# A change to a kernel

A Trainium2 kernel in raw Bass. Each change is traced through the code before it is run; then its result is given, and at the end why.

## The inputs

From the reference program:

~~~python
D_MODEL = 2048
BATCH = 1
SEQ = 256
DEPTH = 1
CHUNK = 64
D_MIX = D_MODEL
D_A = D_MIX // 2
D_B = D_MIX // 4
D_C = D_MIX - D_A - D_B
CONV_A = 3
GMLP_BLOCK = 128
HEADS_B = 4
HEAD_DIM_B = D_B // HEADS_B
CONV_C = 31
D_IN = 3 * D_A + 2 * D_B + 2 * D_C
N_EXPERTS = 32
N_GROUPS = 8
EXPERTS_PER_GROUP = N_EXPERTS // N_GROUPS
TOP_K = 2
D_EXPERT = D_MODEL // 4
MOE_BLOCK = 256
LN_EPS = 1e-5
DEEPNORM_ALPHA = (2 * DEPTH) ** 0.25
DEEPNORM_BETA = (8 * DEPTH) ** -0.25
kernel_name = "hybrid_conv_gmlp_conformer_grouped_moe_deepnorm"
_drawn_inputs = setup_inputs
def setup_inputs(seed: int = 0) -> dict:
    key = jax.random.key(seed)
    ks = jax.random.split(key, 24)
    L, D, E, F = DEPTH, D_MODEL, N_EXPERTS, D_EXPERT
    nrm = lambda k, shape, scale: jax.random.normal(k, shape, jnp.float32) * scale
    return {
        "x": nrm(ks[0], (BATCH, SEQ, D), 1.0),
        "ln_in_g": 1.0 + nrm(ks[1], (D,), 0.02),
        "ln_in_b": nrm(ks[2], (D,), 0.02),
        "w_in": nrm(ks[3], (L, D, D_IN), D ** -0.5),
        "conv_a": nrm(ks[4], (L, CONV_A, D_A), CONV_A ** -0.5),
        "gate_ws": nrm(ks[5], (L, HEADS_B, GMLP_BLOCK, GMLP_BLOCK), GMLP_BLOCK ** -0.5),
        "gate_bs": 1.0 + nrm(ks[6], (L, HEADS_B, GMLP_BLOCK), 0.1),
        "ln_v_g": 1.0 + nrm(ks[7], (L, D_B), 0.02),
        "ln_v_b": nrm(ks[8], (L, D_B), 0.02),
        "conv_c": nrm(ks[9], (L, CONV_C, D_C), CONV_C ** -0.5),
        "conv_c_b": nrm(ks[10], (L, D_C), 0.02),
        "ln_c_g": 1.0 + nrm(ks[11], (L, D_C), 0.02),
        "ln_c_b": nrm(ks[12], (L, D_C), 0.02),
        "w_out": nrm(ks[13], (L, D_MIX, D), DEEPNORM_BETA * D_MIX ** -0.5),
        "ln1_g": 1.0 + nrm(ks[14], (L, D), 0.02),
        "ln1_b": nrm(ks[15], (L, D), 0.02),
        "w_router": nrm(ks[16], (D, E), D ** -0.5),
        "b_router": nrm(ks[17], (E,), 0.01),
        "w1": nrm(ks[18], (L, E, D, F), D ** -0.5),
        "w3": nrm(ks[19], (L, E, D, F), D ** -0.5),
        "w2": nrm(ks[20], (L, E, F, D), DEEPNORM_BETA * F ** -0.5),
        "ln2_g": 1.0 + nrm(ks[21], (L, D), 0.02),
        "ln2_b": nrm(ks[22], (L, D), 0.02),
    }
def setup_inputs(seed=0):
    import zlib
    import numpy as np
    out = dict(_drawn_inputs(seed))
    spreads = {}
    factors = {'ln_v_g': 8.0,
     'ln_v_b': 14.447,
     'conv_c_b': 3.38,
     'ln_c_g': 13.762,
     'ln_c_b': 8.0,
     'ln2_g': 7.641,
     'ln2_b': 7.818}
    for name, (base, spread) in spreads.items():
        noise = np.random.default_rng([zlib.crc32(name.encode()), seed]).standard_normal(out[name].shape)
        drawn = base * np.exp(spread * noise) if base else spread * noise
        out[name] = __import__('jax').numpy.asarray(drawn.astype(out[name].dtype))
    for name, factor in factors.items():
        out[name] = (out[name] * factor).astype(out[name].dtype)
    return out
~~~

## The kernel

This version passes the check below. Parts that the changes do not touch are left out, as marked.

~~~python
from contextlib import ExitStack
import concourse.bass as bass
from concourse import mybir
P = 128
F32 = mybir.dt.float32
F32R = mybir.dt.float32r
I32 = mybir.dt.int32
ALU = mybir.AluOpType
ACT = mybir.ActivationFunctionType
AX_X = mybir.AxisListType.X
EPS = 1e-5
ALPHA = 2.0 ** 0.25
FAR = 1e30
def hybrid_layer(nc, x, ln_in_g, ln_in_b, w_in, conv_a, gate_ws, gate_bs, ln_v_g, ln_v_b,
                 conv_c, conv_c_b, ln_c_g, ln_c_b, w_out, ln1_g, ln1_b, w_router, b_router,
                 w1, w3, w2, ln2_g, ln2_b, out):
    _, SEQ, D = x.shape
    TT = SEQ // P
    KT = D // P
    TAPS_A, D_A = conv_a.shape[1:]
    TAPS_C, D_C = conv_c.shape[1:]
# ... lines 22 to 27 left out
    CW = 512
    CT = CW // P
    NG, GE = 8, 4
    CAP = 64
    BLOCKS = SEQ // CAP
    PAIRS = E // 2
    NC = D // CW
    N_IN = w_in.shape[2] // CW
# ... lines 36 to 52 left out
    UNITS = KT // UNIT
    U_LEN = UNIT * CW
    UNIT_FLOATS = 2 * U_LEN
    assert UNIT_FLOATS == HALF * CW == TT * D
# ... lines 57 to 59 left out
    GROUPS = KT // 4
# ... lines 61 to 68 left out
    with ExitStack() as ctx:
        def sb(name, shape, dt=F32):
            return ctx.enter_context(nc.sbuf_tensor(name, shape, dt))
        def sem(name):
            return ctx.enter_context(nc.semaphore(name))
# ... lines 74 to 79 left out
        area_a = sb("area_a", [P, TT, D])
        area_b = sb("area_b", [P, TT, D])
        c_at = aligned()
        area_c = sb("area_c", [P, KT, SEQ])
        d_at = aligned()
        area_d = sb("area_d", [P, KT, SEQ])
        area_g = sb("area_g", [P, 2, D])
# ... lines 87 to 93 left out
        APART = (c_at - low_at) // (4 * SEQ)
        assert APART * 4 * SEQ == c_at - low_at
        in_both = nc.alloc_sbuf_tensor_at("in_both", [P, APART + KT, SEQ], F32R, offset=low_at)
        in_part = [in_both[:, APART:APART + KT, :], in_both[:, 0:KT, :]]
        assert raw_bytes + 4 * (U_LEN * SPLITS + KT * SEQ) <= 4 * 5 * UNIT_FLOATS
# ... lines 99 to 101 left out
        flat_a = area_a[:].rearrange("p t d -> p (t d)")
        flat_g = area_g[:].rearrange("p t d -> p (t d)")
        def quarter(flat, n):
            return flat[:, n * CT * SEQ:(n + 1) * CT * SEQ]
# ... lines 106 to 115 left out
        for parts, width in ((CT, PAD_C + SEQ), (CT, PAD_A + SEQ), (1, CW), (CT, ROWS), (HEADS, BLK), (HEADS, BLK),
# ... lines 117 to 129 left out
        before = sb("before", [P, P])
# ... lines 131 to 137 left out
        rstd = sb("rstd", [P, TT, 4])
        v_stats = sb("v_stats", [P, TT, 6])
        c_rstd = sb("c_rstd", [P, 2, SEQ])
# ... lines 141 to 146 left out
        flat_d = area_d[:].rearrange("p k s -> p (k s)")
# ... lines 148 to 165 left out
        LAST_COLS = slice((NC - 1) * CW, NC * CW)
        scaled_row = c_rstd[:].rearrange("p r s -> p (r s)")
        gathered = area_c[:].rearrange("p k s -> p (k s)")[:, 0:KT * P].rearrange("p (k s) -> p k s", k=KT)
        hidden_t_2 = area_c[:].rearrange("p k s -> p (k s)")[:, KT * P:KT * P + CW].rearrange("p (f s) -> p f s", f=FT)
        one_hot_t_2 = nc.alloc_sbuf_tensor_at("one_hot_t_2", [P, TT, P], F32R, offset=c_at + 4 * (KT * P + CW))
        s_brt = sem("router_shift_loaded")
        s_rt, s_g2, s_gain = sem("router_weights_loaded"), sem("ln2_rows_loaded"), sem("gain_loaded")
        s_x = [sem(f"x_loaded{t}") for t in range(TT)]
        s_small, s_ws, s_g, s_vrow, s_out = (
            sem(n) for n in ("rows_loaded", "ws_loaded", "ln_rows_loaded", "v_rows_loaded", "stored"))
        raw_loaded = [sem(f"raw_unit_loaded{i}") for i in range(UNITS)]
        s_ln, ln_turned, ln_chan_ready = sem("ln_rows_loaded_small"), sem("ln_rows_turned"), sem("ln_chan_ready")
        h_cm_ready = [sem(f"h_channel_major_ready{i}") for i in range(2)]
        in_low_pool = sem("in_low_pool_ready")
        loaded = [sem(f"expert_half_loaded{i}") for i in range(PLACES)]
# ... lines 181 to 187 left out
        normed_pool = sem("last_input_half_normed")
        in_high, in_low = sem("in_high_ready"), sem("in_low_ready")
        consts = sem("consts_ready")
# ... lines 191 to 196 left out
        scale_ready, normed, stats_done = sem("norm_scale_ready"), sem("normed"), sem("stats_done")
# ... lines 198 to 220 left out
        last_normed, last_turned, last_scaled, last_back, last_out = (
            sem(f"last_columns_{name}") for name in ("normed", "turned", "scaled", "turned_back", "out"))
# ... lines 223 to 240 left out
        ln2_scale, ln2_shift = ln2_slot[:, 0:D], ln2_slot[:, D:2 * D]
        def quarter_of(m, r):
            if m == HELD[1]:
                return flat_a[:, r * D:(r + 1) * D]
            if m == HELD[0]:
                return (flat_d[:, 0:D], area_c[:].rearrange("p k s -> p (k s)")[:, KT * P:KT * P + D])[r]
            return slots[slot_of(m)][:, r * D:(r + 1) * D]
# ... lines 248 to 252 left out
        def wide_psum(n):
            banks = psum[:, WIDE[n]:WIDE[n] + CT, :]
            return banks[:, :, 0:SEQ], banks[:, :, SEQ:2 * SEQ]
        def channel_psum(n):
            return chunk_psum(n).rearrange("p b (c s) -> p (b c) s", s=SEQ)
        def spread(row):
            return row.partition_broadcast(P)
        def group_of(g, t):
            half, r = divmod(g, 2)
            rows_of = area_a[:, t, half * D // 2:(half + 1) * D // 2].rearrange("p (s k) -> p k s", s=P)
            return (area_b[:, t, g * CW:(g + 1) * CW].rearrange("p (k s) -> p k s", k=UNIT),
                    rows_of[:, r * UNIT:(r + 1) * UNIT])
        block = ctx.enter_context(nc.Block())
# ... lines 266 to 272 stand in the diff
                part, i = divmod(j, 2)
                return (w1, w3, w2)[part // 2][0, 2 * pair + i].rearrange("(h p r) d -> h p (r d)", h=2, p=P)[part % 2]
            def load_small():
                sp.dma_start(rows[0:TAPS_C, :], conv_c[0]).then_inc(s_small, 16)
# ... lines 277 to 292 left out
            def load_quarter(m, r):
                sp.dma_start(quarter_of(m, r), half_matrix(m % STEP_UNITS, m // STEP_UNITS)[:, r * D:(r + 1) * D]).then_inc(
# ... lines 295 to 331 left out
            for freed, quarters in ((UNITS - 3, ((3, 0), (HELD[0], 0))), (UNITS - 2, ((3, 1), (6, 0), (6, 1))),
                                    (UNITS - 1, ((4, 0), (5, 0))), (UNITS, ((4, 1), (5, 1), (7, 0), (HELD[0], 1)))):
                sp.wait_ge(units_done, N_UNITS - UNITS + freed)
                for m, r in quarters:
# ... lines 336 to 342 stand in the diff
            N_HALVES = PAIRS * STEP_UNITS
            in_turn = [m for m in range(SPLIT_FILLS + PLACES) if m not in HELD]
            for i in range(PLACES, in_turn.index(SPLIT_FILLS), 2):
                held = in_turn[i - PLACES]
# ... lines 347 to 364 left out
            def load_pair(m, j, pair):
                for r in range(2):
                    for i in range(2):
                        sp.dma_start(quarter_of(m + i, r), half_matrix(j + i, pair)[:, r * D:(r + 1) * D]).then_inc(
# ... lines 369 to 387 left out
            def load_ln2_rows():
                for r, src in enumerate((ln2_g[0], ln2_b[0])):
                    sp.dma_start(ln2_slot[:, r * D:(r + 1) * D], spread(src)).then_inc(s_g2, 16)
# ... lines 391 to 407 left out
            for h in range(2):
                for t in range(TT):
# ... lines 410 to 412 left out
                    cols = slice(h * D // 2, (h + 1) * D // 2)
                    sp.dma_start(out[0, t * P:(t + 1) * P, cols], area_b[:, t, cols]).then_inc(s_out, 16)
            sp.wait_ge(s_out, 16 * 2 * TT)
        @block.gpsimd
        def _(pool):
            nc.gpsimd.memset(ones[:], 1.0).then_inc(consts, 1)
            nc.gpsimd.memset(mean_w[:], 1.0 / D_C).then_inc(consts, 1)
            pool.wait_ge(consts, 1)
            nc.gpsimd.affine_select(out=ident[:], in_=ones[:], compare_op=ALU.is_equal, fill=0.0, base=0,
                                    pattern=[[-1, P]], channel_multiplier=1).then_inc(consts, 1)
            nc.gpsimd.affine_select(out=before[:], in_=ones[:], compare_op=ALU.is_gt, fill=0.0, base=0,
                                    pattern=[[1, P]], channel_multiplier=-1).then_inc(consts, 1)
            nc.gpsimd.iota(slot_no[:], pattern=[[0, 2 * TT], [1, CAP]], base=1, channel_multiplier=0,
                           allow_small_or_imprecise_dtypes=True).then_inc(consts, 1)
            nc.gpsimd.iota(group_key[:], pattern=[[0, TT], [-1, NG]], base=NG, channel_multiplier=0,
                           allow_small_or_imprecise_dtypes=True).then_inc(consts, 1)
            nc.gpsimd.memset(glu[:, :, 0:PAD_C], 0.0).then_inc(consts, 1)
# ... lines 430 to 459 stand in the diff
                                          area_b[:, t, k * P:(k + 1) * P], ident[:])
                    mm.then_inc(extra_ready, 1)
            pe.wait_ge(s_ln, 16 * 2)
            pe.transpose(psum[:, 7, 0:2 * KT], ln_rows, ident[0:2 * KT, 0:2 * KT]).then_inc(ln_turned, 1)
            def keep_clock(n, bank):
# ... lines 465 to 476 stand in the diff
                return w_high[u % SPLITS], w_low[u % UNITS]
            def wide_channels(n, after):
                for q in range(UNITS):
                    high, low = unit(UNITS * n + q)
                    for k in range(UNIT):
                        kk = UNIT * q + k
                        for c in range(CT):
                            chan_cols = slice(c * P, (c + 1) * P)
# ... lines 485 to 488 left out
                            mm = pe.matmul(bank[:, 0:SEQ], low[:, k, chan_cols], in_part[0][:, kk, :], start=False,
# ... lines 490 to 493 left out
            def channels(n, after=()):
# ... lines 495 to 508 left out
                for q in range(UNITS):
                    if n == 0 and q == 0:
                        w = w_high[0], w_low[0]
                        pe.wait_ge(first_high, 1)
                        pe.wait_ge(first_low, 1)
                    else:
# ... lines 515 to 521 stand in the diff
                        if n == 0 and kk == UNIT // 2:
                            unit(0)
                        for c in range(CT):
                            for a, b in PRODUCTS:
                                mm = pe.matmul(o[:, c, :], w[a][:, k, c * P:(c + 1) * P], in_part[b][:, kk, :],
# ... lines 527 to 531 left out
            def tokens(n, after=()):
# ... lines 533 to 536 left out
                for q in range(UNITS):
                    w = unit(UNITS * n + q)
                    if n == N_IN:
                        pe.wait_ge(in_high, TT * KT // 4 + (1 if q == 0 else UNITS))
                        pe.wait_ge(in_low, GROUPS + (1 if q == 0 else UNITS))
# ... lines 542 to 545 left out
                    for k, t in order:
                        kk = UNIT * q + k
                        for a, b in PRODUCTS:
                            mm = pe.matmul(o[:, t, :], in_part[a][:, kk, t * P:(t + 1) * P], w[b][:, k, :],
# ... lines 550 to 568 left out
            tokens(2)
# ... lines 570 to 572 left out
            z = psum[:, 4:6, :].rearrange("p b (h s) -> p (b h) s", s=SEQ)
# ... lines 574 to 581 left out
            def mean_c():
                pe.wait_ge(drained[0], 3)
                pe.wait_ge(c_summed, 1)
                pe.matmul(psum[:, 6, 0:SEQ], mean_w[:], tile_sums[:, 0, 0:SEQ], start=True, stop=True).then_inc(c_mean, 1)
            def variance_c():
                pe.wait_ge(c_sq, 1)
                pe.matmul(psum[:, 7, 0:SEQ], mean_w[:], tile_sums[:, 2, 0:SEQ], start=True, stop=True).then_inc(c_var, 1)
# ... lines 589 to 593 left out
            def turn_sums(c):
# ... lines 595 to 600 left out
                for t in range(TT):
# ... lines 602 to 607 left out
                    for j in range(CT):
                        at = c * CW + j * P
                        mm = pe.transpose(psum[:, 6 + t, j * P:(j + 1) * P], area_a[:, t, at:at + P], ident[:])
                    mm.then_inc(r_turned, 1)
            def logits_part(c):
# ... lines 613 to 615 left out
                for j in range(CT):
                    mm = pe.matmul(psum[j * E:(j + 1) * E, 4, 0:SEQ], w_scaled[:, CT * c + j, :],
                                   area_d[:, CT * c + j, :], start=c == 0, stop=c == NC - 2, skip_group_check=True)
# ... lines 619 to 627 left out
            def logits_rest():
                for t in range(TT):
                    pe.wait_ge(r_kept, TT * (NC - 1) + t + 1)
                    for k in range(KT - CT, KT):
                        mm = pe.matmul(psum[:, 5, t * E:(t + 1) * E], area_d[:, k, t * P:(t + 1) * P],
# ... lines 633 to 643 left out
            tokens(N_IN)
            tokens(N_IN + 1, {1: [(turn_sums, 0)]})
            tokens(N_IN + 2, {1: [(turn_sums, 1)], 2: [(logits_part, 0)]})
            tokens(N_IN + 3, {0: [(logits_part, 1)], 1: [(turn_sums, 2)], 2: [(logits_part, 2)]})
# ... lines 648 to 650 left out
            keep_clock(7, 4)
# ... lines 652 to 657 left out
            def gather(it, b, g):
                for j in range(4):
                    for t in range(TT):
                        mm = pe.matmul(psum[:, 2 + g % 2, j * P:(j + 1) * P],
                                       area_b[:, t, (4 * g + j) * P:(4 * g + j + 1) * P],
# ... lines 663 to 675 left out
            def arrived_again(i2, n):
# ... lines 677 to 681 left out
                return [[slots[one % SLOTS][:, r * D:(r + 1) * D] for r in range(2)] for one in pair]
# ... lines 683 to 693 left out
            def combine_apart(it, c):
# ... lines 695 to 699 left out
                if last:
                    for t in range(TT):
                        pe.matmul(psum[:, 2 + t, :], ident[:], area_a[:, t, LAST_COLS], start=True, stop=False)
# ... lines 703 to 759 left out
            def hidden_rows(f, halves):
                w = [half[f % 2].rearrange("p (c d) -> p c d", c=NC) for half in halves]
# ... lines 762 to 789 left out
            def last_rows(f, c, halves, signal):
                pe.wait_ge(signal[f], 16 * 2)
                for i in range(2):
                    mm = pe.matmul(psum[i * CAP:(i + 1) * CAP, 4 + c, :], hidden_t_2[:, f, i * CAP:(i + 1) * CAP],
                                   halves[i], start=f == 0, stop=f == FT - 1)
# ... lines 795 to 798 left out
            def last_two_steps():
# ... lines 800 to 843 left out
                for f in range(FT):
                    if f == FT - 1:
                        combine_apart(b, 2)
                    last_rows(f, 3, [narrow[1][:, i, f, :] for i in range(2)], s_tail)
# ... lines 848 to 854 stand in the diff
            last_two_steps()
            pe.wait_ge(flag_ready, 1)
            more = pe.value_load(overflow[0:1, 0:1], min_val=0, max_val=1)
            with pe.If(more > 0):
# ... lines 859 to 878 left out
                pe.wait_ge(last_scaled, t + 1)
                turn_columns(last_nt[:, t, :], 6 + t, last_back)
        @block.scalar
        def _(act):
# ... lines 883 to 894 stand in the diff
                    act.activation(dst, src, ACT.Identity,
                                   scale=rstd[:, t, 2:3], bias=rstd[:, t, 3:4]).then_inc(normed, 1)
            def bring_table(n, function):
                act.activation(table_scratch[:, n:n + 1], ones[:, 0:1], function)
# ... lines 899 to 903 left out
            def input_plain(g):
                t, k = divmod(4 * g, KT)
                act.wait_ge(extra_ready, g + 1)
                for j in range(4):
                    ins = act.activation(area_d[:, k + j, t * P:(t + 1) * P], psum[:, TURN_BANK[g], j * P:(j + 1) * P],
                                         ACT.Identity, scale=ln_chan[:, 0, k + j:k + j + 1],
                                         bias=ln_chan[:, 1, k + j:k + j + 1])
                ins.then_inc(h_cm_ready[1], 1)
            def input_high(g):
                t, k = divmod(4 * g, KT)
                e, n = brought[g]
                act.wait_ge(h_cm_ready[e], n + 1)
# ... lines 916 to 938 stand in the diff
                act.wait_ge(h0_ready, 2 * TT)
                act.dma_start(v_rows[:, 0, :], spread(ln_v_g[0])).then_inc(s_vrow, 16)
                act.dma_start(v_rows[:, 1, :], spread(ln_v_b[0])).then_inc(s_vrow, 16)
                act.dma_start(gate_shift, spread(gate_bs[0])).then_inc(s_vrow, 16)
# ... lines 943 to 953 left out
            def after_chunk(n):
# ... lines 955 to 959 left out
                elif n in WIDE:
                    if n == 7:
                        act.wait_ge(drained[2], 2)
                    dst = {3: u_cm, 5: gated_x[:, :, PAD_A:], 6: area_d[:, 0:CT, :], 7: plain}[n]
# ... lines 964 to 967 left out
            def silu_c():
                act.wait_ge(c_norm, 1)
                for c in range(CT):
                    act.activation(area_d[:, 12 + c, :], yc[:, c, :], ACT.Silu,
                                   scale=chan[:, c, TAPS_C + 1:TAPS_C + 2],
                                   bias=chan[:, c, TAPS_C + 2:TAPS_C + 3]).then_inc(yc_done, 1)
            def output_high(q):
# ... lines 975 to 983 left out
                rows_q = slice(4 * q, 4 * q + 4)
                act.activation(in_part[0][:, rows_q, :], area_d[:, rows_q, :], ACT.Copy).then_inc(in_high, 1)
            def keep_sums(c):
                for t in range(TT):
                    act.wait_ge(r_turned, TT * c + t + 1)
                    act.activation(area_d[:, CT * c:CT * (c + 1), t * P:(t + 1) * P],
                                   psum[:, 6 + t, :].rearrange("p (j s) -> p j s", j=CT),
                                   ACT.Copy).then_inc(r_kept, 1)
            for u in range(1, N_UNITS):
# ... lines 993 to 998 left out
                if u == 4 * UNITS:
                    root(3, slice(0, TT))
# ... lines 1001 to 1023 left out
            act.activation(logit_part, psum[:, 4, 0:SEQ], ACT.Copy).then_inc(part_kept, 1)
            keep_sums(3)
            root(4, slice(0, TT))
# ... lines 1027 to 1029 left out
            act.wait_ge(scale_ready, TT * 2)
            for g in range(UNITS // 2):
                normalise_group(g)
            def keep_gathered(it, groups):
                for g in groups:
                    act.wait_ge(gather_ready, 4 * it + g + 1)
                    for k in range(4 * g, 4 * g + 4):
                        ins = act.activation(gathered[:, k, :], psum[:, 2 + g % 2, k % 4 * P:(k % 4 + 1) * P],
                                             ACT.Identity, scale=gain[:, 0, k:k + 1], bias=gain[:, 1, k:k + 1])
# ... lines 1039 to 1069 left out
            def last_step():
# ... lines 1071 to 1075 left out
                def halves(ap):
                    return ap.rearrange("p (f s) -> p f s", s=P)
                for c in range(NC):
                    keep_y_high(it - 1, c)
                    if c == 1:
                        act.wait_ge(gt_ready, PAIRS)
                        act.activation(last_gain, psum[:, 0, TT * P:TT * P + 2 * CT], ACT.Copy)
                        act.activation(one_hot_t_2[:], halves(psum[:, 0, 0:TT * P]), ACT.Copy).then_inc(gt_drained, 1)
                act.wait_ge(half_turned, 1)
                act.activation(hidden_t_2[:, 0:FT // 2], halves(psum[:, 0, 0:FT // 2 * P]), ACT.Copy).then_inc(half_kept, 1)
                act.wait_ge(ht_ready, PAIRS)
                act.activation(hidden_t_2[:, FT // 2:FT], halves(psum[:, 1, 0:FT // 2 * P]),
# ... lines 1088 to 1106 left out
            root(5, slice(0, TT))
            act.wait_ge(scale_ready, TT * 3)
            for t in range(TT):
                act.activation(last_n[:, t, :], psum[:, 2 + t, :], ACT.Identity,
                               scale=rstd[:, t, 2:3], bias=rstd[:, t, 3:4]).then_inc(last_normed, 1)
            for t in range(TT):
                act.wait_ge(last_turned, t + 1)
                for j in range(CT):
                    ins = act.activation(last_nt[:, t, j * P:(j + 1) * P], psum[:, 4 + t, j * P:(j + 1) * P], ACT.Identity,
                                         scale=last_gain[:, j:j + 1], bias=last_gain[:, CT + j:CT + j + 1])
                ins.then_inc(last_scaled, 1)
            for t in range(TT):
                act.wait_ge(last_back, t + 1)
                act.activation(area_b[:, t, LAST_COLS], psum[:, 6 + t, :], ACT.Copy).then_inc(last_out, 1)
        @block.vector
        def _(dve):
# ... lines 1123 to 1128 left out
            def variance(t):
                v.tensor_scalar(rstd[:, t, 0], mv[:, t, 1], EPS, None, ALU.add).then_inc(var_ready, 1)
            def inverse_root(n, t):
                dve.wait_ge(root_ready, n)
                link(v.reciprocal(rstd[:, t, 2], rstd[:, t, 1]))
            def norm_scale(n, one):
                inverse_root(n, one)
                v.scalar_tensor_tensor(out=rstd[:, one, 3], in0=mv[:, one, 0], scalar=-1.0, in1=rstd[:, one, 2],
                                       op0=ALU.mult, op1=ALU.mult).then_inc(scale_ready, one.stop - one.start)
            def scale_shift(t, h):
# ... lines 1139 to 1153 stand in the diff
                link(v.bn_aggr(mv[:, t, :], stats[:, t]))
                variance(slice(t, t + 1))
# ... lines 1156 to 1165 stand in the diff
                for j in range(4):
                    ins = v.tensor_scalar(area_d[:, k + j, t * P:(t + 1) * P],
                                          psum[:, TURN_BANK[g], j * P:(j + 1) * P], ln_chan[:, 0, k + j:k + j + 1],
                                          ln_chan[:, 1, k + j:k + j + 1], ALU.mult, ALU.add)
                ins.then_inc(h_cm_ready[0], 1)
            def low(u):
                dve.wait_ge(high_ready, u + 1)
# ... lines 1173 to 1183 stand in the diff
                            ALU.subtract).then_inc(low_ready, 1)
            input_plain(1)
            low(1)
            input_low(1)
            input_plain(2)
            low(2)
            input_low(2)
            input_plain(3)
            input_low(3)
            def glu_product():
                dve.wait_ge(drained[0], 1)
                dve.wait_ge(drained[1], 1)
                dve.wait_ge(consts, CONSTS)
                dve.wait_ge(extra_drained, 3)
                dve.wait_ge(h0_ready, 2 * TT)
                link(v.tensor_tensor(glu[:, :, PAD_C:], plain, sigm, ALU.mult))
            def conv_c_taps(first, end):
                for k in range(first, end):
                    for c in range(CT):
# ... lines 1203 to 1205 left out
                        src = glu[:, c, k:k + SEQ]
                        if k == 0:
                            ins = v.tensor_scalar(yc[:, c, :], src, tap, chan[:, c, TAPS_C:TAPS_C + 1],
                                                  ALU.mult, ALU.add)
                        else:
                            ins = v.scalar_tensor_tensor(out=yc[:, c, :], in0=src, scalar=tap, in1=yc[:, c, :],
                                                         op0=ALU.mult, op1=ALU.add)
                        ins.then_inc(conv_c_step, 1)
            v_ps = chunk_psum(2)
            def v_statistics():
# ... lines 1216 to 1219 left out
                variance(slice(0, TT))
            def v_normalise():
                inverse_root(3, slice(0, TT))
                link(v.tensor_scalar(v_tm[:, 0, :], v_ps[:, 0, :], mv[:, 0, 0:1], rstd[:, 0, 2:3],
                                     ALU.subtract, ALU.mult))
                v.tensor_scalar(v_tm[:, 1, :], v_ps[:, 1, :], mv[:, 1, 0:1], rstd[:, 1, 2:3],
                                ALU.subtract, ALU.mult).then_inc(drained[2], 1)
                dve.wait_ge(drained[2], 1)
                dve.wait_ge(s_vrow, 16 * 3)
                link(v.tensor_tensor(v_tm, v_tm, v_rows[:, 0:1, :].to_broadcast([P, TT, CW]), ALU.mult))
                v.tensor_tensor(v_tm, v_tm, v_rows[:, 1:2, :].to_broadcast([P, TT, CW]),
                                ALU.add).then_inc(vn_ready, 1)
            def add_parts(n, dst):
                dve.wait_ge(wide_kept, list(WIDE).index(n) + 1)
                return v.tensor_tensor(dst, dst, wide_psum(n)[1], ALU.add)
            def gate_b():
                dve.wait_ge(z_ready, 1)
                z = psum[:, 4:6, :].rearrange("p b (h s) -> p (b h) s", s=SEQ)
                link(v.tensor_tensor(work[:, :, 0:P], z[:, :, 0:P], gate_shift, ALU.add))
                v.tensor_tensor(work[:, :, P:SEQ], z[:, :, P:SEQ], gate_shift, ALU.add).then_inc(z_used, 1)
                dve.wait_ge(z_used, 1)
                dve.wait_ge(drained[0], 2)
                v.tensor_tensor(area_d[:, 8:12, :], work, u_cm, ALU.mult).then_inc(y_b_done, 1)
            def add_tiles(src, first, summed):
                pair = tile_sums[:, first:first + 2, 0:SEQ]
                link(v.tensor_tensor(pair, src[:, 0:2, :], src[:, 2:4, :], ALU.add))
                v.tensor_tensor(pair[:, 0, :], pair[:, 0, :], pair[:, 1, :], ALU.add).then_inc(summed, 1)
# ... lines 1247 to 1249 left out
            def norm_c_difference():
                dve.wait_ge(c_mean, 1)
                mean = psum[:, 6:7, 0:SEQ].to_broadcast([P, CT, SEQ])
                link(v.tensor_tensor(yc, yc, mean, ALU.subtract))
                link(v.tensor_tensor(sigm, yc, yc, ALU.mult))
                add_tiles(sigm, 2, c_sq)
            def norm_c():
                dve.wait_ge(c_var, 1)
                v.tensor_scalar(c_rstd[:, 0, :], psum[:, 7, 0:SEQ], EPS, None, ALU.add).then_inc(c_varused, 1)
                dve.wait_ge(root_ready, 4)
                link(v.reciprocal(c_rstd[:, 0, :], c_rstd[:, 1, :]))
                v.tensor_tensor(yc, yc, c_rstd[:, 0:1, :].to_broadcast([P, CT, SEQ]), ALU.mult).then_inc(c_norm, 1)
            def router_weights():
                dve.wait_ge(s_rt, 16)
                dve.wait_ge(extra_drained, 2)
                for dst, r in ((w_scaled, 2), (w_rt, 3)):
                    by = ln_chan[:, r, :].unsqueeze(2).to_broadcast([P, KT, E])
                    link(v.tensor_tensor(dst, w_rt, by, ALU.mult))
                link(v.tensor_reduce(w_sums[:, 0, :], w_scaled.rearrange("p k e -> p e k"), AX_X, ALU.add))
                v.tensor_reduce(w_sums[:, 1, :], w_rt.rearrange("p k e -> p e k"), AX_X,
                                ALU.add).then_inc(w_sums_ready, 1)
            def gated_input(a):
# ... lines 1272 to 1276 left out
                v.tensor_tensor(gated_x[:, :, PAD_A:], plain, gated_x[:, :, PAD_A:] if a == 0 else channel_psum(n + 1),
                                ALU.mult).then_inc(drained[2], 1)
                dve.wait_ge(drained[2], 2 + a)
                dve.wait_ge(y_b_done, 1)
            def conv_a_taps(a, begin, end):
                first = CT * TAPS_A * a
                for k in range(begin, end):
                    for c in range(CT):
# ... lines 1285 to 1287 left out
                        src = gated_x[:, c, k:k + SEQ]
                        if k == 0:
                            ins = v.tensor_scalar(work[:, c, :], src, tap, None, ALU.mult)
                        else:
                            ins = v.scalar_tensor_tensor(out=work[:, c, :], in0=src, scalar=tap, in1=work[:, c, :],
                                                         op0=ALU.mult, op1=ALU.add)
                        ins.then_inc(conv_step, 1)
            def gate_a(a):
# ... lines 1296 to 1298 left out
                dst = area_d[:, CT * a:CT * (a + 1), :]
                if a == 0:
                    link(add_parts(n, dst))
                v.tensor_tensor(dst, work, dst if a == 0 else channel_psum(n), ALU.mult).then_inc(drained[0], 1)
            def low_output(q, turn):
                dve.wait_ge(in_high, TT * KT // 4 + turn + 1)
                tiles = slice(4 * q, 4 * q + 4)
                v.tensor_tensor(in_part[1][:, tiles, :], area_d[:, tiles, :], in_part[0][:, tiles, :].bitcast(F32),
                                ALU.subtract).then_inc(in_low, 1)
            def residual(n):
                cols = slice((n - N_IN) * CW, (n - N_IN + 1) * CW)
                for t in range(TT):
# ... lines 1311 to 1314 left out
                    v.scalar_tensor_tensor(out=area_a[:, t, cols], in0=area_b[:, t, cols], scalar=ALPHA,
                                           in1=chunk_psum(n)[:, t, :], op0=ALU.mult, op1=ALU.add).then_inc(
# ... lines 1317 to 1321 left out
                    link(v.bn_stats(stats[:, t, n - N_IN, :], area_a[:, t, cols]))
                    if n == N_MIX - 1:
                        link(v.bn_aggr(mv[:, t, :], stats[:, t]))
            link(v.tensor_reduce(fold[:], ident[:].rearrange("p (j e) -> p e j", e=E), AX_X, ALU.add))
# ... lines 1326 to 1402 left out
            variance(slice(0, TT))
            norm_scale(5, slice(0, TT))
            dve.wait_ge(scale_ready, TT * 2)
# ... lines 1406 to 1411 left out
            for t in range(TT):
                link(v.scalar_tensor_tensor(out=logit_bias[:, t * E:(t + 1) * E], in0=logit_rows[:, 0, :],
                                            scalar=rstd[:, t, 3:4], in1=logit_rows[:, 1, :],
                                            op0=ALU.mult, op1=ALU.add))
            dve.wait_ge(logits_ready, 1)
            for t in range(TT):
                ins = v.scalar_tensor_tensor(out=small[:, t * E:(t + 1) * E], in0=psum[:, 5, t * E:(t + 1) * E],
                                             scalar=rstd[:, t, 2:3], in1=logit_bias[:, t * E:(t + 1) * E],
                                             op0=ALU.mult, op1=ALU.add)
# ... lines 1421 to 1425 left out
            link(v.tensor_tensor(t2(sel), t2(probs), b_rt[:].unsqueeze(1).to_broadcast([P, TT, E]), ALU.add))
# ... lines 1427 to 1437 left out
            link(v.tensor_reduce(g4(wins), beats, AX_X, ALU.add))
            link(v.scalar_tensor_tensor(out=small, in0=wins, scalar=GE - 2.5, in1=sel, op0=ALU.is_ge, op1=ALU.mult))
            scores, first, scratch = (rt_2[:, 2 * TT * E + n * NGT:2 * TT * E + (n + 1) * NGT] for n in range(3))
            link(v.tensor_reduce(scores, g4(small), AX_X, ALU.add))
            best = rstd[:, :, 0]
# ... lines 1443 to 1446 left out
            link(v.tensor_tensor(c3, c3, group_key[:], ALU.mult))
            link(v.tensor_reduce(best, c3, AX_X, ALU.max))
            link(v.tensor_tensor(d3, c3, by_tile, ALU.is_equal))
            v.scalar_tensor_tensor(out=g4(picks), in0=g4(wins), scalar=GE - 2.5,
                                   in1=first.unsqueeze(2).to_broadcast([P, NGT, GE]),
                                   op0=ALU.is_ge, op1=ALU.mult).then_inc(picks_ready, 1)
# ... lines 1453 to 1459 left out
            link(v.scalar_tensor_tensor(out=rank[:, :, 0:E], in0=t2(psum[:, 1, 0:TT * E]), scalar=1.0, in1=t2(picks),
                                        op0=ALU.add, op1=ALU.mult))
            place(0, 0)
            for g in range(UNITS // 2, UNITS):
                for t in range(TT):
                    dst, src = group_of(g, t)
                    v.tensor_scalar(dst, src, rstd[:, t, 2:3], rstd[:, t, 3:4], ALU.mult, ALU.add).then_inc(
# ... lines 1467 to 1469 left out
            link(v.tensor_tensor(small, probs, picks, ALU.mult))
            v.tensor_scalar(overflow[:], best[:, 0:1], float(CAP), None, ALU.is_gt).then_inc(flag_ready, 1)
            dve.wait_ge(flag_ready, 1)
            link(v.tensor_reduce(best, t2(small), AX_X, ALU.add))
            link(v.reciprocal(best, best))
            for b in range(BLOCKS + 1):
                ins = v.tensor_tensor(gate[:, :, b * E:(b + 1) * E], t2(small),
                                      best.unsqueeze(2).to_broadcast([P, TT, E]), ALU.mult)
            ins.then_inc(gates_done, 1)
            for b in range(1, BLOCKS + 1):
                link(v.tensor_scalar(rank[:, :, b * E:(b + 1) * E], rank[:, :, 0:E], -1.0 * CAP * b, None, ALU.add))
# ... lines 1481 to 1484 left out
            def hide(it, last=False):
# ... lines 1486 to 1491 left out
                for h in range(2):
                    cols = slice(h * CW // 2, (h + 1) * CW // 2)
                    ins = v.scalar_tensor_tensor(out=hidden[:, cols].rearrange("p (r n) -> p n r", r=2),
                                                 in0=silu_h[:, cols].rearrange("p (n r) -> p n r", r=2),
                                                 scalar=slot_gate[:],
                                                 in1=psum[:, 1, cols].rearrange("p (n r) -> p n r", r=2),
                                                 op0=ALU.mult, op1=ALU.mult)
# ... lines 1499 to 1501 left out
            def keep_y_low(it, c):
                dve.wait_ge(y_high_ready, NC * it + c + 1)
                v.tensor_tensor(y_low[:, c % 2, :], psum[:, 4 + c, :], y_high[:, c % 2, :].bitcast(F32),
                                ALU.subtract).then_inc(y_drained, 1)
            def keep_combined(c, at):
                dve.wait_ge(comb_ready, c + 1)
                cols = slice(c * CW, (c + 1) * CW)
                v.tensor_scalar(area_a[:, 0, cols], psum[:, at, :], 1.0, None, ALU.mult)
                v.tensor_scalar(area_a[:, 1, cols], psum[:, at + 1, :], 1.0, None, ALU.mult).then_inc(comb_added, 1)
            def add_combined(it, c, at, done=False, fresh=False):
# ... lines 1512 to 1514 left out
                cols = slice(c * CW, (c + 1) * CW)
                v.tensor_tensor(area_a[:, 0, cols], area_a[:, 0, cols], psum[:, at, :], ALU.add)
                v.tensor_tensor(area_a[:, 1, cols], area_a[:, 1, cols], psum[:, at + 1, :],
                                ALU.add).then_inc(comb_added, 1)
                if done:
                    dve.wait_ge(comb_added, NC * it + c + 1)
                    v.bn_stats(stats[:, 0, c, :], area_a[:, 0, cols])
                    v.bn_stats(stats[:, 1, c, :], area_a[:, 1, cols]).then_inc(stats_done, 1)
            def add_last(c):
                dve.wait_ge(comb_ready, NC * (PAIRS - 1) + c + 1)
                cols = slice(c * CW, (c + 1) * CW)
                for t in range(TT):
                    v.tensor_tensor(area_a[:, t, cols], area_a[:, t, cols], psum[:, 2 * (c % 2) + t, :],
                                    ALU.add).then_inc(comb_added if t == TT - 1 else first_added, 1)
            def last_statistics(c, t):
                cols = slice(c * CW, (c + 1) * CW)
                if t == 0:
                    dve.wait_ge(first_added, c + 1)
                    v.bn_stats(stats[:, 0, c, :], area_a[:, 0, cols])
                else:
                    dve.wait_ge(comb_added, NC * (PAIRS - 1) + c + 1)
                    v.bn_stats(stats[:, 1, c, :], area_a[:, 1, cols]).then_inc(stats_done, 1)
# ... lines 1537 to 1548 left out
            def lows_and_adds(it, done, fresh=False):
                for c in range(0, NC, 2):
                    for i in range(2):
                        keep_y_low(it, c + i)
                    for i in range(2):
# ... lines 1554 to 1560 stand in the diff
                    return ap.rearrange("p (s q) -> p s q", q=2 * UNIT)
                for t in range(TT):
                    rows_of = area_b[:, t, half * D // 2:(half + 1) * D // 2].rearrange("p (q s) -> p s q", q=2 * UNIT)
                    link(v.tensor_tensor(by_channel(scaled_row), rows_of[:, part * CAP:(part + 1) * CAP],
                                         by_channel(psum[:, SPREAD_BANK, :]), ALU.mult))
                    cols = area_a[:, t, c * CW:(c + 1) * CW]
                    link(v.tensor_tensor(cols, cols, scaled_row, ALU.add))
                    ins = v.tensor_tensor(cols, cols, psum[:, SPREAD_BANK + 1, :], ALU.add)
# ... lines 1569 to 1595 left out
            with dve.If(more > 0):
                last_two_columns()
                for t in range(TT):
                    ins = v.tensor_scalar(area_a[:, t, LAST_COLS], psum[:, 2 + t, :], 1.0, None, ALU.mult)
# ... lines 1600 to 1609 left out
                for t in range(TT):
                    ins = v.tensor_scalar(psum[:, 2 + t, :], area_a[:, t, LAST_COLS], 1.0, None, ALU.mult)
# ... lines 1612 to 1617 left out
            variance(slice(0, TT))
            dve.wait_ge(s_g2, 16 * 2)
            for m in range(2 * TT):
                h, t = divmod(m, TT)
                cols = slice(0, D // 2) if h == 0 else slice(D // 2, D - CW)
                link(v.scalar_tensor_tensor(out=area_b[:, t, cols], in0=area_a[:, t, cols], scalar=mv[:, t, 0:1],
                                            in1=ln2_scale[:, cols], op0=ALU.subtract, op1=ALU.mult))
                if m == 0:
                    norm_scale(6, slice(0, TT))
                    dve.wait_ge(scale_ready, TT * 3)
                v.scalar_tensor_tensor(out=area_b[:, t, cols], in0=area_b[:, t, cols], scalar=rstd[:, t, 2:3],
                                       in1=ln2_shift[:, cols], op0=ALU.mult, op1=ALU.add).then_inc(y_out, 1)
# ... lines 1630 to 1648 left out
~~~

## The check

Each version is built for the chip and then run in the instruction-level simulator with its race detector on. The run must end, and the outputs must be finite and agree with the reference within bounds. A version can fail by a data race, a semaphore race, a deadlock, NaN or inf, wrong values, a read of memory that it has not written, or a refusal by the build. The simulator fills memory that was never written with NaN and refuses most reads of bytes that still belong to an earlier tile.

## Change 1, to the kernel above

~~~diff
--- before.py
+++ after.py
@@ -266,7 +266,9 @@
         @block.sync
         def _(sp):
             for t in range(TT):
-                sp.dma_start(area_a[:, t, :], x[0, t * P:(t + 1) * P, :]).then_inc(s_x[t], 16)
+                for h in range(2):
+                    cols = slice(h * D // 2, (h + 1) * D // 2)
+                    sp.dma_start(area_a[:, t, cols], x[0, t * P:(t + 1) * P, cols]).then_inc(s_x[t], 16)
             for r, src in enumerate((ln_in_g, ln_in_b)):
                 sp.dma_start(ln_rows[r * KT:(r + 1) * KT, :], src.rearrange("(k p) -> k p", p=P)).then_inc(s_ln, 16)
             def half_matrix(j, pair):
@@ -336,7 +338,7 @@
                     if (m, r) == (HELD[0], 0):
                         sp.wait_ge(half_summed, 1)
                     load_quarter(m, r)
-            sp.wait_ge(normed, 2 * TT - 1 + UNITS // 2 * TT)
+            sp.wait_ge(normed, TT + UNITS // 2 * TT)
             sp.wait_ge(normed_late, 2 * TT)
             for r in range(2):
                 load_quarter(HELD[1], r)
@@ -430,30 +432,26 @@
             nc.gpsimd.memset(gated_x[:, :, 0:PAD_A], 0.0).then_inc(consts, 1)
             pool.wait_ge(consts, 8)
             nc.gpsimd.memset(ws_t[P // 2:P, :, 0:BLK // 2], 0.0).then_inc(consts, 1)
-            pool.wait_ge(scale_ready, TT)
-            nc.gpsimd.tensor_scalar(area_b[:, 1, D // 2:D], area_a[:, 1, D // 2:D], rstd[:, 1, 2:3], rstd[:, 1, 3:4],
-                                    ALU.mult, ALU.add).then_inc(normed_pool, 1)
+            for t, cols in ((0, slice(D // 2, D)), (1, slice(0, D // 2))):
+                pool.wait_ge(scale_ready, t + 1)
+                nc.gpsimd.tensor_scalar(area_b[:, t, cols], area_a[:, t, cols], rstd[:, t, 2:3], rstd[:, t, 3:4],
+                                        ALU.mult, ALU.add).then_inc(normed_pool, 1)
             def input_low(k):
                 pool.wait_ge(in_high, TT * k + 1)
                 tiles = slice(4 * k, 4 * k + 4)
                 nc.gpsimd.tensor_tensor(in_part[1][:, tiles, 0:P], area_d[:, tiles, 0:P],
                                         in_part[0][:, tiles, 0:P].bitcast(F32), ALU.subtract).then_inc(in_low_pool, 1)
             input_low(0)
-            for k in range(1, GROUPS):
-                input_low(k)
             pool.wait_ge(s_rows, 16 * 2)
             nc.gpsimd.tensor_scalar(rows_1, rows_1, ALPHA, None, ALU.mult).then_inc(rows_scaled, 1)
         CONSTS = 9
         @block.tensor
         def _(pe):
             pe.wait_ge(consts, CONSTS)
-            def turn_rows(ready, t):
+            def turn_rows(t):
                 for g in range(KT // 4):
                     if g % 2 == 0:
-                        if 2 * t + g // 2 == 2 * TT - 1:
-                            pe.wait_ge(normed_pool, 1)
-                        else:
-                            pe.wait_ge(ready, 2 * t + g // 2 + 1)
+                        pe.wait_ge(normed if t == g // 2 else normed_pool, t + 1)
                     for j in range(4):
                         k = 4 * g + j
                         mm = pe.transpose(psum[:, TURN_BANK[GROUPS * t + g], j * P:(j + 1) * P],
@@ -465,12 +463,12 @@
                 for _ in range(n):
                     pe.matmul(psum[:, bank, 0:2 * TT * CAP], ones[:], slot_no[:].rearrange("p t s -> p (t s)"),
                               start=True, stop=True)
-            keep_clock(5, 4)
-            turn_rows(normed, 0)
+            keep_clock(1, 4)
+            turn_rows(0)
             pe.wait_ge(ln_chan_ready, 1)
-            turn_rows(normed, 1)
+            turn_rows(1)
             pe.wait_ge(h_cm_ready[0], 1)
-            keep_clock(4, 0)
+            keep_clock(3, 0)
             def unit(u):
                 pe.wait_ge(high_ready, u + 1)
                 pe.wait_ge(low_ready, u + 1)
@@ -515,7 +513,7 @@
                         w = unit(UNITS * n + q)
                     if n == 0:
                         pe.wait_ge(in_high, TT * (q + 1))
-                        pe.wait_ge(in_low_pool, q + 1)
+                        pe.wait_ge(in_low_pool, 1)
                         pe.wait_ge(in_low, q + 1)
                     for k in range(UNIT):
                         kk = UNIT * q + k
@@ -848,7 +846,7 @@
                 combine_apart(b, 3)
             pe.wait_ge(onehot_ready, 1)
             for g in range(2):
-                pe.wait_ge(normed, 2 * TT - 1 + TT * (g + 1))
+                pe.wait_ge(normed, TT + TT * (g + 1))
                 gather(0, 0, g)
             for it in range(PAIRS - 2):
                 step(it, it == 0)
@@ -883,12 +881,11 @@
             def root(n, t):
                 act.wait_ge(var_ready, n)
                 act.activation(rstd[:, t, 1], rstd[:, t, 0], ACT.Sqrt).then_inc(root_ready, 1)
-            def normalise_tile(t, halves):
+            def normalise_half(t):
                 act.wait_ge(scale_ready, t + 1)
-                for h in range(halves):
-                    cols = slice(h * D // 2, (h + 1) * D // 2)
-                    act.activation(area_b[:, t, cols], area_a[:, t, cols], ACT.Identity,
-                                   scale=rstd[:, t, 2:3], bias=rstd[:, t, 3:4]).then_inc(normed, 1)
+                cols = slice(t * D // 2, (t + 1) * D // 2)
+                act.activation(area_b[:, t, cols], area_a[:, t, cols], ACT.Identity,
+                               scale=rstd[:, t, 2:3], bias=rstd[:, t, 3:4]).then_inc(normed, 1)
             def normalise_group(g):
                 for t in range(TT):
                     dst, src = group_of(g, t)
@@ -916,23 +913,23 @@
                 at = slice(k, k + 4), slice(t * P, (t + 1) * P)
                 act.activation(in_part[0][:, at[0], at[1]], area_d[:, at[0], at[1]], ACT.Copy).then_inc(in_high, 1)
             root(1, slice(0, 1))
-            normalise_tile(0, 2)
+            normalise_half(0)
             act.wait_ge(ln_turned, 1)
             act.activation(ln_chan[:, 0:2], psum[:, 7, 0:2 * KT].rearrange("p (r k) -> p r k", r=2),
                            ACT.Copy).then_inc(ln_chan_ready, 1)
             act.wait_ge(ln_chan_ready, 1)
             root(2, slice(1, 2))
-            normalise_tile(1, 1)
             act.wait_ge(raw_loaded[0], 16)
             first, rest = slice(0, UNIT // 2), slice(UNIT // 2, UNIT)
             act.activation(w_high[0][:, first], raw_unit(0)[:, first], ACT.Copy).then_inc(first_high, 1)
+            normalise_half(1)
             input_high(0)
+            input_high(4)
             act.activation(w_high[0][:, rest], raw_unit(0)[:, rest], ACT.Copy).then_inc(high_ready, 1)
-            input_high(4)
             for q in range(1, GROUPS):
-                input_plain(GROUPS + q)
                 if q < SPLITS:
                     high(q)
+                input_plain(GROUPS + q)
                 input_high(q)
                 input_high(GROUPS + q)
             def load_rows():
@@ -1139,15 +1136,13 @@
                 dve.wait_ge(s_g, 32)
                 cols = slice(h * D // 2, (h + 1) * D // 2)
                 dst = area_b[:, t, cols]
-                if 2 * t + h == 2 * TT - 1:
-                    dve.wait_ge(normed_pool, 1)
-                else:
-                    dve.wait_ge(normed, 2 * t + h + 1)
+                dve.wait_ge(normed if t == h else normed_pool, t + 1)
                 link(v.tensor_tensor(dst, dst, area_g[:, 0, cols], ALU.mult))
                 v.tensor_tensor(dst, dst, area_g[:, 1, cols], ALU.add).then_inc(h0_ready, 1)
             for t in range(TT):
-                dve.wait_ge(s_x[t], 16)
                 for c in range(NC):
+                    if c % 2 == 0:
+                        dve.wait_ge(s_x[t], 16 * (c // 2 + 1))
                     link(v.bn_stats(stats[:, t, c, :], area_a[:, t, c * CW:(c + 1) * CW]))
                     if t == 1 and c == 0:
                         norm_scale(1, slice(0, 1))
@@ -1156,10 +1151,10 @@
             norm_scale(2, slice(1, 2))
             dve.wait_ge(ln_chan_ready, 1)
             def input_low(q):
-                tiles = slice(4 * q, 4 * q + 4)
+                tiles, tokens = slice(4 * q, 4 * q + 4), slice(P if q == 0 else 0, SEQ)
                 dve.wait_ge(in_high, TT * (q + 1))
-                v.tensor_tensor(in_part[1][:, tiles, P:SEQ], area_d[:, tiles, P:SEQ],
-                                in_part[0][:, tiles, P:SEQ].bitcast(F32), ALU.subtract).then_inc(in_low, 1)
+                v.tensor_tensor(in_part[1][:, tiles, tokens], area_d[:, tiles, tokens],
+                                in_part[0][:, tiles, tokens].bitcast(F32), ALU.subtract).then_inc(in_low, 1)
             def input_plain(g):
                 t, k = divmod(4 * g, KT)
                 dve.wait_ge(extra_ready, g + 1)
@@ -1173,11 +1168,11 @@
                 v.tensor_tensor(w_low[u % UNITS][:], raw_unit(u), w_high[u % SPLITS][:].bitcast(F32),
                                 ALU.subtract).then_inc(low_ready, 1)
             input_plain(0)
-            input_plain(4)
             first, rest = slice(0, UNIT // 2), slice(UNIT // 2, UNIT)
             dve.wait_ge(first_high, 1)
             v.tensor_tensor(w_low[0][:, first], raw_unit(0)[:, first], w_high[0][:, first].bitcast(F32),
                             ALU.subtract).then_inc(first_low, 1)
+            input_plain(4)
             input_low(0)
             dve.wait_ge(high_ready, 1)
             v.tensor_tensor(w_low[0][:, rest], raw_unit(0)[:, rest], w_high[0][:, rest].bitcast(F32),
@@ -1554,7 +1549,7 @@
                         add_combined(it, c + i, COMBINED[i], done, fresh)
             def scaled_x1(c):
                 dve.wait_ge(rows_spread, c + 1)
-                dve.wait_ge(normed, 2 * TT - 1 + UNITS // 2 * TT)
+                dve.wait_ge(normed, TT + UNITS // 2 * TT)
                 dve.wait_ge(comb_added, NC * (LATE_ROWS + c - 1) + c + 1)
                 half, part = divmod(c, 2)
                 def by_channel(ap):
~~~

### Trace

1. The diff, hunk by hunk.
 - sync: each `x` tile load into `area_a[:, t, :]` becomes two DMAs of 1024 columns. Both increment `s_x[t]` by 16.
 - sync: the `normed` wait before the HELD quarters goes from `2 * TT - 1 + UNITS // 2 * TT` to `TT + UNITS // 2 * TT`.
 - gpsimd: normalises (t=0, high half) and (t=1, low half) with two `normed_pool` increments. `input_low(1..GROUPS-1)` are removed.
 - tensor: `turn_rows` picks `normed` or `normed_pool`. `keep_clock` counts become 1 and 3. The `in_low_pool` wait becomes 1.
 - tensor: the gather wait on `normed` is rebased to TT.
 - scalar: `normalise_half(t)` replaces `normalise_tile`. `high(q)` moves before `input_plain`, and `input_high(4)` before the second part of `w_high[0]`.
 - vector: `scale_shift` waits and `s_x[t]` waits change. `input_low` covers all tokens for q > 0. `input_plain(4)` moves after `first_low`. The `scaled_x1` wait is rebased.

2. `normed` counts. TT = 256/128 = 2. The scalar engine now runs `normalise_half(0)` and `normalise_half(1)`, giving 1 and 2; before, there were 3 = 2*TT-1. Later groups add TT each, so group g = 0 ends at 4 = TT + TT*(0+1) and g = 1 at 6. The three rebased waits (sync, PE gather, `scaled_x1`) agree with this.

3. Halves of `area_b`. ACT writes (t=0, cols 0:1024) and (t=1, cols 1024:2048). Pool writes (0, 1024:2048) and (1, 0:1024). All four are covered once. PE `turn_rows(0)`: g=0 waits `normed` >= 1, g=2 waits `normed_pool` >= 1. `turn_rows(1)`: g=0 has t=1, g//2=0, so `normed_pool` >= 2; g=2 waits `normed` >= 2. Each wait names the writer of the half read. `scale_shift` uses the same test with h and also matches. Closed by `normed if t == h else normed_pool`.

4. Pool reads of `rstd`. `norm_scale(1, slice(0, 1))` raises `scale_ready` by 1 and `norm_scale(2, slice(1, 2))` to 2. Pool waits `t + 1`, so columns 2 and 3 of its row exist. The operands are SBUF, so GpSimd may take them. No fault.

5. `in_part[1]` coverage. For q = 0 Pool writes tokens 0:128 after `in_high` >= 1, and DVE writes 128:256 after `in_high` >= 2. For q = 1, 2, 3 DVE writes 0:256 after 4, 6, 8. Is `in_high` in matching order on ACT? The order is `input_high(0)`, `input_high(4)`, then (1), (5), (2), (6), (3), (7), so 2(q+1) covers both token halves of tile group q. PE waits `in_low_pool` >= 1 and `in_low` >= q+1. DVE posts one `in_low` per call, so the total remains 4 = GROUPS and the later `GROUPS + ...` waits keep their base. Closed.

6. Could the reorder deadlock? ACT waits `raw_loaded[0]`, posts `first_high`, then does `normalise_half(1)`. DVE issued `norm_scale(2, ...)` earlier, so `scale_ready` >= 2 does not depend on `first_high`. DVE then does `input_plain(0)` (`extra_ready` >= 1, from PE's tile 0 turns), waits `first_high`, and does `input_plain(4)` (`extra_ready` >= 5, from `turn_rows(1)`, which needs Pool's second half and `ln_chan_ready`). ACT `input_high(0)` and `input_high(4)` need DVE's plain 0 and 4, neither of which needs `high_ready`. DVE `input_low(0)` needs `in_high` 2, now posted before ACT's `rest` copy. DVE's `high_ready` >= 1 then follows.
 First trip q=1: ACT `high(1)` posts `high_ready` 2 before `input_plain(5)`, while DVE does `input_plain(1)`, `low(1)`, `input_low(1)`. `input_low(1)` needs `in_high` 4, which needs ACT's `input_plain(5)` and DVE's `input_plain(1)`, both ahead. The waits inside `high` are left out. No cycle shows in print.

7. `rows_1` on Pool now follows `input_low(0)` alone. It still waits `s_rows` >= 32. The placement of `rows_1` and the load's gating are left out; nothing printed gives a conflict. The `keep_clock` matmuls write banks 4 and 0 as before, only fewer times.

8. The `x` load. Sync issues, with no wait between them:
 `sp.dma_start(area_a[:, t, cols], x[...]).then_inc(s_x[t], 16)` for t=0 h=0, t=0 h=1, t=1 h=0, t=1 h=1. So `s_x[0]` has two increments of 16 in flight, as has `s_x[1]`.
 DVE waits `dve.wait_ge(s_x[t], 16 * (c // 2 + 1))` at c = 0 for 16 and at c = 2 for 32. NC = 2048/512 = 4, so c = 0, 1 read columns 0:1024 and c = 2, 3 read 1024:2048.
 Does the value 16 identify the h=0 transfer? The Trainium skill's DMA page says that a DMA's 16 is built of +1 writes from engines that finish independently, that completion is not FIFO per issuing engine, and that with two DMAs in flight on one semaphore a wait for the first 16 can pass on the second's early completions. Each half has 128 partitions on both sides, so k = 16. Eight units from h=0 and eight from h=1 already reach 16 while partitions of h=0 are missing.
 Is there another wait closing it before `bn_stats(stats[:, 0, 0, :], area_a[:, 0, 0:512])`? The printed loop has only the c = 0 wait ahead of that read. Being on the same sync queue does not order the two completions. The question stays open and becomes a finding: the wait for 16 can be met by different increments.

9. Do printed waits elsewhere share this form? `s_ln` is waited at 16*2 after two DMAs, `s_vrow` at 16*3 after three, `s_g` at 32, `s_g2` at 16*2. For `s_vrow`, `s_g` and `s_g2` those are totals, which are sound whatever the order. `raw_loaded` has `UNITS` semaphores; its later waits are left out. The old `s_x[t]` had one DMA and a wait of 16. The intermediate wait is therefore new with this diff. The c = 2 wait for 32 is a total and covers all later readers of the tile, Pool and ACT included, through `scale_ready`.

10. Weighing. The rearranged normalisation, the `normed` rebasing and the `in_low` split all close in steps 2 to 6. The fault is the first wait on `s_x[0]` for 16 with two unordered increments of 16 outstanding. It is met at DVE's first statistics instruction, and its structure is independent of data. The unordered read of `area_a` is its consequence, but the ambiguous wait comes first. The forecast is a semaphore race on `s_x[0]`; the remaining chance lies in a detector that takes same-queue DMAs as ordered.

Verdict before the run: it fails with a semaphore race (chance of passing: 7 in 100).

### Result

The version failed with a semaphore race.

~~~text
SemaphoreRace: DVE (I-7611) waits for semaphore $104 x_loaded0 >= 16, which can be met by SP (I-63) (incremented it to 16) and also by SP (I-64) (incremented it to 32): on hardware the wait may pass after either.
~~~

## Trying a fix

Step 8 found this: $104 is x_loaded0, and SP's I-63 and I-64 are the two half loads of tile 0, unordered, either able to meet DVE's wait for 16 at I-7611. x_loaded1 has the same form. Each half needs its own semaphore.

~~~diff
--- before.py
+++ after.py
@@ -171,5 +171,5 @@
         s_brt = sem("router_shift_loaded")
         s_rt, s_g2, s_gain = sem("router_weights_loaded"), sem("ln2_rows_loaded"), sem("gain_loaded")
-        s_x = [sem(f"x_loaded{t}") for t in range(TT)]
+        s_x = [sem(f"x_loaded{i}") for i in range(2 * TT)]
         s_small, s_ws, s_g, s_vrow, s_out = (
             sem(n) for n in ("rows_loaded", "ws_loaded", "ln_rows_loaded", "v_rows_loaded", "stored"))
@@ -269,5 +269,5 @@
                 for h in range(2):
                     cols = slice(h * D // 2, (h + 1) * D // 2)
-                    sp.dma_start(area_a[:, t, cols], x[0, t * P:(t + 1) * P, cols]).then_inc(s_x[t], 16)
+                    sp.dma_start(area_a[:, t, cols], x[0, t * P:(t + 1) * P, cols]).then_inc(s_x[2 * t + h], 16)
             for r, src in enumerate((ln_in_g, ln_in_b)):
                 sp.dma_start(ln_rows[r * KT:(r + 1) * KT, :], src.rearrange("(k p) -> k p", p=P)).then_inc(s_ln, 16)
@@ -1143,5 +1143,5 @@
                 for c in range(NC):
                     if c % 2 == 0:
-                        dve.wait_ge(s_x[t], 16 * (c // 2 + 1))
+                        dve.wait_ge(s_x[2 * t + c // 2], 16)
                     link(v.bn_stats(stats[:, t, c, :], area_a[:, t, c * CW:(c + 1) * CW]))
                     if t == 1 and c == 0:
~~~

Each of the four semaphores receives one increment of 16, so a wait for 16 names exactly one load. DVE takes index 2t at c = 0 and 2t + 1 at c = 2, before scale_ready releases Pool and ACT. Two more semaphores are needed, and their total is not printed. A left-out use of s_x or in_low_pool, or a fault hidden behind this early race, could still show, but the printed counts agree, so a pass is likely. Chance of passing: 87 in 100.

The patched version failed with a data race.

~~~text
RaceCondition: Serialization hazard (Pool instruction with Q7 core 0 writing SBUF partitions 64-79 then Pool instruction with Q7 core 4 writing SBUF partitions 64-79): the earlier instruction is Pool instruction #14 and engine Pool is only synchronized with Pool instructions through #13 when the current instruction issues; two Q7 cores both reading, or both writing, the same 16 SBUF partitions at the same time can corrupt data and hang the Pool engine (seen on trn2 hardware). Make the Pool engine wait for the earlier instruction's completion before it issues the current one.
Earlier instruction:
I-828 :  PL Memset wait:S[consts_ready]>=8 out=[dt.float32@slot0_set+265504:[[4096, 64], [128, 4], [1, 64]]] mode=Const constant=0  update:S[consts_ready]++1
Current instruction:
[cut]
~~~

### A second try, on top of the first

The semaphore race on x_loaded0 is gone; a data race it hid now shows. The earlier instruction, I-828 (Pool #14), is the memset of ws_t[P // 2:P], so core 0 writes partitions 64-79. The current one is cut; the next printed Pool instruction is the tensor_scalar for t = 0, starting at partition 0, where core 4 writes 64-79. Before change 1 Pool waited scale_ready >= TT, which followed ACT's root(2), ln_chan_ready, ln_turned and PE's consts wait for 9, hence the memset. Change 1's wait scale_ready >= 1 comes from tile 0 alone, without that chain. A repair can make Pool wait for the memset: it is the ninth and last consts increment. A direct wait for 9 keeps the early start that waiting for scale_ready 2 would undo.

~~~diff
--- before.py
+++ after.py
@@ -433,4 +433,5 @@
             pool.wait_ge(consts, 8)
             nc.gpsimd.memset(ws_t[P // 2:P, :, 0:BLK // 2], 0.0).then_inc(consts, 1)
+            pool.wait_ge(consts, 9)
             for t, cols in ((0, slice(D // 2, D)), (1, slice(0, D // 2))):
                 pool.wait_ge(scale_ready, t + 1)
~~~

The printed increments of consts total nine, all on Pool, so the wait for 9 passes only after the memset has completed and depends on no other engine; it cannot deadlock. The later printed tensor operations start at partition 0 and give each core the same partitions. The remaining risk is rows_1, whose layout is left out and which now follows input_low(0) directly, or another ordering that the removed Pool work supplied. These weigh less than the closed hazard. Chance of passing: 84 in 100.

The patched version passed the check.

The run passed, so the patched version holds in the simulator; it was not run on a chip. It cures both faults, keeps the split load and gives up only Pool's overlap with its last `consts` memset. "comes from tile 0 alone" is inexact: `norm_scale(1, slice(0, 1))` is issued after the first `bn_stats` of tile 1.

## Why change 1 failed

The first rule stands in the message ("may pass after either") and in the Trainium skill's DMA page: engines finish independently, so a later DMA's early completions can fill the count for an earlier one. A chip would be harmed too: `bn_stats` could read partitions of `area_a` that have not landed. Before the change each `s_x[t]` had one DMA.

The second rule is that consecutive Pool instructions are not a barrier between Q7 cores. The cores are counted from the operand's start partition, so two of them can write the same 16 partitions unless Pool waits for the earlier instruction. Before the change, `pool.wait_ge(scale_ready, TT)` gave that order by way of the tensor engine's wait for `CONSTS`; `pool.wait_ge(scale_ready, t + 1)` at t = 0 does not. This hazard is real on trn2.

The trace in hindsight. The trace reached the cause of the first failure. Step 8 decided it, and step 9 rightly kept the wait for 32 apart as a total. The second fault escaped it: step 4 asked whether `rstd` was ready and the operands were in SBUF, and ended with "No fault", and step 10 counted the rearranged normalisation as closed, but no step asked what else the old Pool wait for `TT` had ordered. Step 6 relied on the left-out bodies of `high` and the left-out table `brought`, step 7 on the left-out load of `rows_1`, and the `s_g` entry in step 9 on loads that are not printed. The result settles the doubt in step 10 over whether the detector takes DMAs of one queue as ordered: it does not for this wait. The failing version's report left the deadlock and coverage checks of steps 5 and 6 open; the patched version, with those lines unchanged, ran to the end with right values.

To carry over. When one load is split into several DMAs on the same semaphore with nothing between them, check every wait for less than the total: of the waits on that semaphore only the full sum shows that any given part has landed, so give an early read of one part a semaphore of its own, or a wait for that part before the next DMA on the same semaphore is issued. When a wait is lowered or moved, list also what it ordered indirectly, earlier instructions of the same engine included.
